# A change to a kernel

A Trainium2 kernel in raw Bass. Each change is traced through the code before it is run; then its result is given, and at the end why.

## The inputs

From the reference program:

~~~python
D_MODEL = 1024
BATCH = 1
SEQ = 256
DEPTH = 1
DEC_BATCH = 8
DEC_SEQ = 8
PAST_LEN = 2048
PAGE_SIZE = 128
HG_W = D_MODEL // 2
HG_DK = 128
HG_DV = 128
HG_H = HG_W // HG_DK
HG_CHUNK = 64
RW_W = D_MODEL - HG_W
RW_N = 64
RW_H = RW_W // RW_N
RW_DECAY_LORA = 64
RW_A_LORA = 64
RW_G_LORA = 128
HG_COLS = 2 * HG_H * HG_DK + 2 * HG_H * HG_DV
RW_COLS = 3 * RW_W + RW_DECAY_LORA + RW_A_LORA + RW_G_LORA
MIX_W = HG_H * HG_DV + RW_W
N_EXPERTS = 32
TOP_K = 4
D_FF = D_MODEL
SWIGLU_LIMIT = 7.0
SWIGLU_ALPHA = 1.702
MOE_BLOCK = 128
NORM_EPS = 1e-6
RW_GN_EPS = 64e-5
kernel_name = "hymba_style_hgrn2_rwkv7_moe_step"
F32 = jnp.float32
_drawn_inputs = setup_inputs
def setup_inputs(seed: int = 0) -> dict:
    key = jax.random.key(seed)
    keys = jax.random.split(key, 32)
    ks = iter([keys[j] for j in range(32)])
    def nrm(shape, s):
        return jax.random.normal(next(ks), shape, F32) * s
    L = DEPTH
    return {
        "x_prompt": nrm((BATCH, SEQ, D_MODEL), 1.0),
        "x_sample": nrm((DEC_BATCH, DEC_SEQ, D_MODEL), 1.0),
        "state_hgrn": nrm((L, DEC_BATCH, HG_H, HG_DK, HG_DV), 0.5),
        "state_rwkv": nrm((L, DEC_BATCH, RW_H, RW_N, RW_N), 0.2),
        "state_shift": nrm((L, DEC_BATCH, D_MODEL), 1.0),
        "norm_mix": 1.0 + nrm((L, D_MODEL), 0.05),
        "w_in": nrm((L, D_MODEL, HG_COLS + RW_COLS), D_MODEL ** -0.5),
        "lb_logits": nrm((L + 1, HG_H * HG_DK), 1.0),
        "hg_norm_w": 1.0 + nrm((L, HG_DV), 0.05),
        "rw_mu": jax.random.uniform(next(ks), (L, RW_COLS), F32, 0.0, 1.0),
        "rw_w0": nrm((L, RW_W), 0.5),
        "rw_w2": nrm((L, RW_DECAY_LORA, RW_W), 0.1),
        "rw_a0": nrm((L, RW_W), 0.1),
        "rw_a2": nrm((L, RW_A_LORA, RW_W), 0.1),
        "rw_g2": nrm((L, RW_G_LORA, RW_W), RW_G_LORA ** -0.5),
        "rw_k_k": 0.85 + nrm((L, RW_W), 0.05),
        "rw_k_a": 1.0 + nrm((L, RW_W), 0.05),
        "rw_r_k": nrm((L, RW_H, RW_N), 0.1),
        "rw_lnx_w": 1.0 + nrm((L, RW_W), 0.05),
        "rw_lnx_b": nrm((L, RW_W), 0.01),
        "w_out": nrm((L, MIX_W, D_MODEL), MIX_W ** -0.5),
        "norm_ffn": 1.0 + nrm((L, D_MODEL), 0.05),
        "w_router": nrm((L, D_MODEL, N_EXPERTS), D_MODEL ** -0.5),
        "b_router": nrm((L, N_EXPERTS), 0.01),
        "w_gate_up": nrm((L, N_EXPERTS, D_MODEL, 2 * D_FF), D_MODEL ** -0.5),
        "b_gate_up": nrm((L, N_EXPERTS, 2 * D_FF), 0.01),
        "w_down": nrm((L, N_EXPERTS, D_FF, D_MODEL), D_FF ** -0.5),
        "b_down": nrm((L, N_EXPERTS, D_MODEL), 0.01),
        "norm_final": 1.0 + nrm((D_MODEL,), 0.05),
    }
def setup_inputs(seed=0):
    import zlib
    import numpy as np
    out = dict(_drawn_inputs(seed))
    spreads = {}
    factors = {'rw_k_k': 3.363, 'b_gate_up': 8.0, 'b_down': 8.0}
    for name, (base, spread) in spreads.items():
        noise = np.random.default_rng([zlib.crc32(name.encode()), seed]).standard_normal(out[name].shape)
        drawn = base * np.exp(spread * noise) if base else spread * noise
        out[name] = __import__('jax').numpy.asarray(drawn.astype(out[name].dtype))
    for name, factor in factors.items():
        out[name] = (out[name] * factor).astype(out[name].dtype)
    return out
~~~

## The kernel

This version passes the check below. Parts that the changes do not touch are left out, as marked.

~~~python
import math
from contextlib import ExitStack
import concourse.bass as bass
# ... lines 4 to 9 stand in the diff
ACT = mybir.ActivationFunctionType
AX = mybir.AxisListType
DM = 1024
KT = DM // P
NP_, NS, TS = 256, 8, 8
NT = NP_ + NS * TS
NTP = NT + NS
TOFF, TN = [0, 128, 256], [128, 128, 64]
HGH, RWH, RN = 4, 8, 64
WIN = 3840
WORDER = [5, 7, 4, 6, 1, 0, 2, 3]
NE, TOPK, DFF = 32, 4, 1024
# ... lines 22 to 27 stand in the diff
LEVELS = [1, 2, 4, 8, 16, 32, 64]
FAR = 4096.0
PR = {}
# ... lines 31 to 44 left out
def psum_units():
    u = []
    def add(stage, n):
        k = sum(1 for s, _ in u if s == stage)
        u.extend((stage, k + i) for i in range(n))
# ... lines 50 to 92 left out
    add("pst", 1)
    add("sout", 4)
    add("mean", 4)
# ... lines 96 to 105 stand in the diff
def build(nc, A, O):
    ctx = ExitStack()
    with ctx:
        def sb(name, shape, dt=F32):
            return ctx.enter_context(nc.sbuf_tensor(name, shape, dt))
        sems = {}
        def S(name):
# ... lines 113 to 119 stand in the diff
        def over(at, n):
            return ring[:, OV + at:OV + at + n]
        W5 = HGH * NT
        mix = sb("mix", [P, 13 * W5])
# ... lines 124 to 133 left out
        ident = sb("ident", [P, P])
# ... lines 135 to 145 left out
        iota = sb("iota", [P, (NBLK + 2) * CAP])
# ... lines 147 to 155 left out
        junk = hTb[:, DM:2 * DM]
        w2a2 = sb("w2a2", [P, NE * 16])
        bgu = w2a2
# ... lines 159 to 169 left out
        banks = [ctx.enter_context(nc.psum_tensor(f"bank{i}", [P, 512], F32)) for i in range(8)]
        def U(stage, k):
            return UPOS[stage, k - 1] + 1
# ... lines 173 to 208 left out
        acc = mix[:, W5:W5 + KT * NT].rearrange("p (c t) -> p c t", t=NT)
# ... lines 210 to 216 left out
        hot = sb("hot", [P, NE])
        msk = sb("msk", [P, 3, NE])
        gate = sb("gate", [P, 3, NE + 2])
# ... lines 220 to 239 stand in the diff
        def rep(ap, n):
            return ap.unsqueeze(1).broadcast_to([ap.shape[0], n, ap.shape[1]])
        def npair(h_):
            return NT if h_ <= 4 else NP_
        NPAIR = NE // 2
        block = ctx.enter_context(nc.Block())
        @block.sync
        def _(sync):
            def load(dst, src, name):
                sync.dma_start(dst, src).then_inc(S(name), 16)
# ... lines 250 to 266 left out
            for n, g in enumerate(WORDER):
                if n >= 6:
                    last = max(i for i, (_, m, _) in enumerate(PROJ) if m == n - 6)
                    sync.wait_ge(S("unit_filled"), U("proj", last + 1))
# ... lines 271 to 276 left out
            sync.wait_ge(S("unit_filled"), U("proj", PPOS[4 * WORDER[5] + 3] + 1))
            load(hs0, A["state_hgrn"][0].rearrange("b h k v -> k b h v"), "hs0_in")
            sync.wait_ge(S("unit_filled"), U("proj", 30))
# ... lines 280 to 288 left out
            sync.wait_ge(S("unit_filled"), U("send", 4))
            load(h[:, 0, :], xp[0, 0:P, :], "xres_in")
            load(h[:, 1, :], xp[0, P:2 * P, :], "xres_in")
            load(h[0:64, 2, :], xs.rearrange("b t d -> (b t) d"), "xres_in")
# ... lines 293 to 335 stand in the diff
                dst = (O[0][0, P * tile:P * tile + P, :] if tile < 2 else O[1].rearrange("b t d -> (b t) d"))
                sync.dma_start(dst, yrow[0:TN[tile], tile, :]).then_inc(S("y_out"), 16)
            sync.wait_ge(S("y_out"), 48)
        @block.gpsimd
        def _(pool):
# ... lines 341 to 365 left out
            def select(out, in_, pattern, base, ch):
                link(g.affine_select(out=out, in_=in_, compare_op=ALU.is_ge, fill=0.0, base=base, pattern=pattern,
                                     channel_multiplier=ch))
# ... lines 369 to 451 left out
            ors = O[6][0].rearrange("(b c) h v k -> c v b h k", c=2)
            for c in range(2):
# ... lines 454 to 459 stand in the diff
        @block.tensor
        def _(pe):
            mm = nc.tensor.matmul
            def free(stage, i):
                n_ = UPOS[stage, i]
                if n_ >= 8:
                    s, k = UNITS[n_ - 8]
                    pe.wait_ge(S(f"{s}_ready"), k + 1)
                return banks[n_ % 8]
            def filled(ins, stage):
                ins.then_inc(S("unit_filled"), 1)
# ... lines 471 to 483 left out
            def proj(n0, n1):
                for n_ in range(n0, n1):
# ... lines 486 to 488 left out
                    b_ = free("proj", n_)
                    w = slot(chunk % 6).rearrange("p (c n) -> p c n", c=KT)
                    nn = NTP if j >= 16 else NT
                    for c in range(KT):
                        last_ = mm(b_[:, 0:nn], w[:, c, P * k:P * k + P], hT[:, c, 0:nn], start=(c == 0), stop=(c == KT - 1))
# ... lines 494 to 715 left out
                    b = free("U", 2 * tile + p)
# ... lines 717 to 747 left out
                        b = free("S", 2 * tile + p)
# ... lines 749 to 784 left out
            pe.wait_ge(S("mixer_done"), 1)
            pe.wait_ge(S("mix_hg"), 1)
            for i in range(2):
                pe.wait_ge(S(f"ring{i}"), 48)
            for tile in range(3):
                for half in range(2):
                    b = free("xo", 2 * tile + half)
                    tn, to = TN[tile], TOFF[tile]
                    for c in range(KT):
                        lhs = (hq if c < 4 else yy)[:, c % 4, to:to + tn]
                        o = (c % 4) * DM + 512 * half
# ... lines 796 to 806 stand in the diff
                for tile in range(3):
                    tn = TN[tile]
                    last = nc.tensor.transpose(b[:, P * tile:P * tile + tn], h2[0:tn, tile, P * c:P * c + P], ident[0:tn, 0:tn])
                filled(last, "h2T")
            pe.wait_ge(S("h2T_ready"), KT)
# ... lines 812 to 820 left out
            for tile in range(3):
                tn = TN[tile]
                for e_ in range(tile):
                    mm(b[0:tn, NE * tile:NE * tile + NE], ones[:, 0:tn], msk[:, e_, :], start=(e_ == 0), stop=False)
                mm(b[0:tn, NE * tile:NE * tile + NE], strict[0:tn, 0:tn], msk[0:tn, tile, :], start=(tile == 0), stop=True)
            for tile in range(3):
# ... lines 827 to 833 stand in the diff
                    for tile_ in range(3):
                        tn_ = TN[tile_]
# ... lines 836 to 919 stand in the diff
                tn, to = TN[tile], TOFF[tile]
                for c in range(KT):
                    last = nc.tensor.transpose(banks[2 * tile + c // 4][0:tn, P * (c % 4):P * (c % 4) + P],
                                               acc[:, c, to:to + tn], ident[:, :])
                last.then_inc(S("acc_turned"), 1)
        @block.scalar
        def _(act):
            a = nc.scalar.activation
            cp = nc.scalar.copy
            def wait_filled(stage, i):
                act.wait_ge(S("unit_filled"), U(stage, i + 1))
                return bank(stage, i)
            def ready(ins, stage):
                ins.then_inc(S(f"{stage}_ready"), 1)
            def norms(k, src, rows=(P, P, 64)):
                for tile_ in range(3):
# ... lines 936 to 938 left out
                    act.wait_ge(S("ssq"), 3 * k + tile_ + 1)
# ... lines 940 to 947 left out
            for n, (j, _, _) in enumerate(PROJ):
                b = wait_filled("proj", n)
                if 12 <= j < 16 or j < 4:
                    if n >= 2:
                        act.wait_ge(S("raw_used"), nraw - 1)
                    dst = hq if j < 4 else hg
# ... lines 954 to 1000 left out
            for tile in range(3):
                tn, to = TN[tile], TOFF[tile]
                src = wait_filled("ho", tile)[:, 0:4 * tn].rearrange("p (j t) -> p j t", t=tn)
# ... lines 1004 to 1026 left out
            act.wait_ge(S("unit_filled"), U("mW", 28))
# ... lines 1028 to 1042 left out
            ready(cp(pout[:, :], wait_filled("pst", 0)[0:64, :]), "pst")
            for q in range(4):
                ready(cp(sout[:, q].rearrange("p j k -> p (j k)"), wait_filled("sout", q)[:, :]), "sout")
            act.wait_ge(S("yc_ready"), 4)
            for j in range(4):
                a(ra[:, j, :], yy[:, j, :], ACT.Square).then_inc(S("ysq"), 1)
            b = wait_filled("var", 0)
            a(nrm[:, 2, 0:16], b[:, 0:16], ACT.Sqrt, scale=1.0 / RN, bias=epst[:, 1:2])
# ... lines 1051 to 1097 stand in the diff
        @block.vector
        def _(dve):
            v = nc.vector
# ... lines 1101 to 1107 left out
            def wait_filled(stage, i):
                dve.wait_ge(S("unit_filled"), U(stage, i + 1))
                return bank(stage, i)
            def norm(k, src, dst, name):
                dve.wait_ge(S("rms"), k + 1)
                link(v.reciprocal(st[:, 3 * k:3 * k + 3], st[:, 3 * k:3 * k + 3]))
                for tile_ in range(3):
                    r_ = TN[tile_]
                    last_ = v.scalar_tensor_tensor(out=dst[0:r_, tile_, :], in0=src[0:r_, tile_, :],
# ... lines 1117 to 1136 left out
            for n_, (j, _, _) in enumerate(PROJ):
                dve.wait_ge(S("proj_ready"), n_ + 1)
                if j < 4 or 12 <= j < 16:
                    dst = hq[:, j, :] if j < 4 else hg[:, j - 12, :]
# ... lines 1141 to 1327 left out
                    b = wait_filled("S", 2 * tile + p)
# ... lines 1329 to 1346 left out
            for j in range(4):
# ... lines 1348 to 1352 left out
                for q in range(4):
                    o = s0t[:, q, j]
                    ins = v.tensor_tensor(o, o, bc(pc[:, j, 2 + 2 * q:4 + 2 * q], RN), ALU.mult)
                signal(ins, "send_ready")
            dve.wait_ge(S("Y_ready"), 6)
            for j in range(4):
                b = wait_filled("mean", j)
                ins = v.tensor_tensor(yy[:, j, :], yy[:, j, :], b[:, 0:NT], ALU.subtract)
# ... lines 1361 to 1368 left out
            for j in range(4):
                b = wait_filled("varb", j)
                ins = v.tensor_tensor(yy[:, j, :], yy[:, j, :], b[:, 0:NT], ALU.mult)
# ... lines 1372 to 1375 left out
            v.tensor_tensor(yy[:, :, :], yy[:, :, :], rg[:, :, :], ALU.mult).then_inc(S("mixer_done"), 1)
            dve.wait_ge(S("xres_in"), 48)
            for x in range(6):
                tn, tile, half = TN[x // 2], x // 2, x % 2
                b = wait_filled("xo", x)
                o = h[0:tn, tile, 512 * half:512 * half + 512]
                signal(v.tensor_tensor(o, o, b[0:tn, :], ALU.add), "xo_ready")
            dve.wait_ge(S("xo_ready"), 6)
# ... lines 1384 to 1390 stand in the diff
            b = wait_filled("logit", 0)
            dve.wait_ge(S("router_in"), 32)
            for tile in range(3):
                tn = TN[tile]
                ins = v.tensor_tensor(lgt[0:tn, tile, :], b[0:tn, NE * tile:NE * tile + NE], brow[0:tn, :], ALU.add)
# ... lines 1396 to 1421 left out
            b = wait_filled("rank", 0)
# ... lines 1423 to 1427 left out
            v.tensor_reduce(flag[0:1, 0:1], b[0:1, 96:96 + NE], AX.X, ALU.max).then_inc(S("rank_ready"), 1)
            dve.wait_ge(S("rank_ready"), 1)
            link(v.tensor_scalar(flag[0:1, 1:2], flag[0:1, 0:1], CAP + 0.5, None, ALU.is_gt))
            v.tensor_copy(flagi[0:1, 0:1], flag[0:1, 1:2]).then_inc(S("flag_ready"), 1)
            def select(k):
                for tile_ in range(3):
                    tn_ = TN[tile_]
                    for s in range(2):
                        last_ = v.tensor_scalar(sel[0:tn_, tile_, CAP * s:CAP * s + CAP],
# ... lines 1437 to 1510 stand in the diff
                tn = TN[tile]
                dve.wait_ge(S("acc_turned"), tile + 1)
                for i in range(2):
                    o = h[0:tn, tile, 512 * i:512 * i + 512]
                    ins = v.tensor_tensor(o, o, banks[2 * tile + i][0:tn, :], ALU.add)
# ... lines 1516 to 1523 left out
def kernel(**inputs):
# ... lines 1525 to 1530 left out
    for name in _INS:
        a = _np.ascontiguousarray(inputs[name])
        arrays[f"in_{name}"] = a
        ins[name] = nc.dram_tensor(f"in_{name}", a.shape, _mybir.dt.from_np(a.dtype), kind="ExternalInput").ap()
# ... lines 1535 to 1538 left out
~~~

## The check

Each version is built for the chip and then run in the instruction-level simulator with its race detector on. The run must end, and the outputs must be finite and agree with the reference within bounds. A version can fail by a data race, a semaphore race, a deadlock, NaN or inf, wrong values, a read of memory that it has not written, or a refusal by the build. The simulator fills memory that was never written with NaN and refuses most reads of bytes that still belong to an earlier tile.

## Change 1, to the kernel above

~~~diff
--- before.py
+++ after.py
@@ -4,6 +4,7 @@
 from concourse import mybir
 P = 128
 F32 = mybir.dt.float32
+F32R = mybir.dt.float32r
 I32 = mybir.dt.int32
 U32 = mybir.dt.uint32
 ALU = mybir.AluOpType
@@ -22,6 +23,13 @@
 CAP = 64
 NBLK = NT // CAP
 CHUNK = 4096
+NCOL = 512
+PIECE = KT // 2 * NCOL
+NW, NHI, NLO = 6, 4, 3
+NWR = 3
+GROUPS = [0, 2, 1, 3]
+NG = len(GROUPS) + DM // NCOL
+NPC = 2 * NG
 EPS, GN_EPS = 1e-6, 64e-5
 EDEC = math.exp(-0.5)
 LIMIT, ALPHA = 7.0, 1.702
@@ -96,10 +104,12 @@
     add("var", 1)
     add("varb", 4)
     add("xo", 6)
-    add("bias", 2)
+    add("bias", 1)
     add("h2T", KT)
     add("logit", 1)
     add("rank", 1)
+    add("gT", 1)
+    add("accb", KT)
     return u
 UNITS = psum_units()
 UPOS = {k: n for n, k in enumerate(UNITS)}
@@ -113,7 +123,16 @@
             if name not in sems:
                 sems[name] = ctx.enter_context(nc.semaphore(name))
             return sems[name]
-        ring = sb("ring", [P, 6 * CHUNK])
+        with nc.sbuf_tensor("ring", [P, 6 * CHUNK], F32, side="right") as ring:
+            pass
+        def later(name, n, dt):
+            return ctx.enter_context(nc.sbuf_tensor(name, [P, n], dt, side="right"))
+        gupb = later("gate_up_sums", 2 * NCOL, F32)
+        h1b = later("hidden_parts", KT * P, F32R)
+        xgb = later("token_parts", 2 * KT * P, F32R)
+        lob = later("low_parts", NLO * PIECE, F32R)
+        wrb = later("raw_pieces", NWR * PIECE, F32)
+        hib = later("high_parts", NHI * PIECE, F32R)
         def slot(i):
             return ring[:, i * CHUNK:(i + 1) * CHUNK]
         OV = 2 * CHUNK
@@ -220,20 +239,27 @@
         rnk = sb("rnk", [P, 3, NE + 2])
         flag = sb("flag", [P, 2])
         flagi = sb("flagi", [1, 1], I32)
-        bdn = sb("bdn", [P, NE * 8])
+        twin = sb("twin", [P, CAP])
         E0 = 3 * W5
-        brows = mix[:, E0:E0 + 768].rearrange("p (a d) -> p a d", d=P)
-        sel = mix[:, E0 + 768:E0 + 768 + 384].rearrange("p (a c) -> p a c", c=P)
-        selg = mix[:, E0 + 1152:E0 + 1536].rearrange("p (a c) -> p a c", c=P)
-        xgf = mix[:, E0 + 1536:E0 + 2560].rearrange("p (c s) -> p c s", s=P)
-        h1 = mix[:, E0 + 2560:E0 + 3584].rearrange("p (n c s) -> p n c s", n=2, s=CAP)
-        yt = mix[:, E0 + 3584:E0 + 4608].rearrange("p (c s) -> p c s", s=P)
-        ytk = mix[:, E0 + 4608:E0 + 5632]
-        scat = mix[:, E0 + 5632:E0 + 5952]
-        gg = mix[:, E0 + 5952:E0 + 6464].rearrange("p (c s) -> p c s", s=CAP)
-        sg = mix[:, E0 + 6464:E0 + 6976].rearrange("p (c s) -> p c s", s=CAP)
-        upv = mix[:, E0 + 6976:E0 + 7488].rearrange("p (c s) -> p c s", s=CAP)
-        assert E0 + 7488 <= 9 * W5
+        brows = mix[:, E0:E0 + 512].rearrange("p (a d) -> p a d", d=P)
+        bdr = mix[0:NE, E0 + 512:E0 + 1536]
+        sel = mix[:, E0 + 1536:E0 + 1920].rearrange("p (a c) -> p a c", c=P)
+        selg = mix[:, E0 + 1920:E0 + 2304].rearrange("p (a n s) -> p a n s", n=2, s=CAP)
+        scat = mix[:, E0 + 2304:E0 + 2624]
+        upv = mix[:, E0 + 2624:E0 + 3136].rearrange("p (c s) -> p c s", s=CAP)
+        gateT = mix[0:NE, E0 + 3136:E0 + 3456]
+        R0, X0 = E0 + 3456, 9 * W5 + 3 * DM
+        assert R0 + 2 * PIECE <= 9 * W5 and X0 + PIECE <= 13 * W5
+        gg = mix[:, 0:512].rearrange("p (c s) -> p c s", s=CAP)
+        sg = mix[:, 512:1024].rearrange("p (c s) -> p c s", s=CAP)
+        ytk = junk
+        def pieces(t, at, n):
+            return [t[:, at + PIECE * i:at + PIECE * (i + 1)].rearrange("p (c n) -> p c n", n=NCOL) for i in range(n)]
+        w32 = pieces(wrb, 0, NWR) + pieces(mix, R0, 2) + pieces(mix, X0, 1)
+        whi, wlo = pieces(hib, 0, NHI), pieces(lob, 0, NLO)
+        gup = gupb[:, :].rearrange("p (n d) -> p n d", n=2)
+        xg = xgb[:, :].rearrange("p (c b n s) -> p c b n s", c=KT, b=2, n=2)
+        h1 = h1b[:, :].rearrange("p (c n s) -> p c n s", n=2, s=CAP)
         yrow = ring[:, 0:3 * DM].rearrange("p (a d) -> p a d", d=DM)
         def bc(ap, n):
             return ap.unsqueeze(2).broadcast_to([ap.shape[0], ap.shape[1], n])
@@ -293,43 +319,44 @@
             sync.wait_ge(S("send_ready"), 4)
             sync.wait_ge(S("unit_filled"), U("sout", 4))
             bg = A["b_gate_up"][0].rearrange("e (c p) -> (e c) p", p=P)
-            bd = A["b_down"][0].rearrange("e (c p) -> (e c) p", p=P)
             load(brows[:, 0:4, :], bg.rearrange("(a q) p -> q a p", q=P), "brow_in")
-            load(brows[:, 4:6, :], bd.rearrange("(a q) p -> q a p", q=P), "brow_in")
+            load(bdr, A["b_down"][0], "brow_in")
             load(gain[:, :], A["norm_ffn"].broadcast_to([P, DM]), "gain2_in")
+            wgu = A["w_gate_up"][0].rearrange("e (c p) n -> p e c n", p=P)
+            wdn = A["w_down"][0].rearrange("e (c p) n -> p e c n", p=P)
+            def piece(e, i, n):
+                j, cs = i // 2, slice(4 * (i % 2), 4 * (i % 2) + 4)
+                if j < len(GROUPS):
+                    src = wgu[:, e, cs, NCOL * GROUPS[j]:NCOL * (GROUPS[j] + 1)]
+                else:
+                    j -= len(GROUPS)
+                    src = wdn[:, e, cs, NCOL * j:NCOL * (j + 1)]
+                load(w32[n], src, f"w{n}_in")
+            def expert(e, x):
+                for i in range(NPC):
+                    n = i % NW
+                    if isinstance(e, int) and e == 0 and i < NW:
+                        continue
+                    sync.wait_ge(S("lo_pool"), NPC * e + i - NW + 2)
+                    sync.wait_ge(S(f"w{n}_in"), 16)
+                    piece(x, i, n)
+            sync.wait_ge(S("mixer_done"), 1)
+            sync.wait_ge(S("rwkv_out"), 128)
+            for i in range(NW):
+                if i == NWR:
+                    sync.wait_ge(S("unit_filled"), U("xo", 6))
+                piece(0, i, i)
             sync.wait_ge(S("unit_filled"), U("logit", 1))
             load(gain[:, :], A["norm_final"].rearrange("(a d) -> a d", a=1).broadcast_to([P, DM]), "gain3_in")
-            wgu = A["w_gate_up"][0].rearrange("e (c p) n -> p e c n", p=P)
-            wdn = A["w_down"][0].rearrange("e (c p) n -> p e c n", p=P)
-            def expert(e, used, k):
-                for i in range(6):
-                    if used:
-                        sync.wait_ge(S(f"wt{i}"), 16)
-                        sync.wait_ge(S(f"used{i}"), k)
-                    if i < 4:
-                        src = wgu[:, e, 2 * i:2 * i + 2, :]
-                        dst = slot(i).rearrange("p (c n) -> p c n", n=2 * DFF)
-                    else:
-                        src = wdn[:, e, 4 * (i - 4):4 * (i - 4) + 4, :]
-                        dst = slot(i).rearrange("p (c n) -> p c n", n=DM)
-                    load(dst, src, f"wt{i}")
-            for i in (2, 3, 4, 5, 0, 1):
-                if i == 2:
-                    sync.wait_ge(S("mixer_done"), 1)
-                    sync.wait_ge(S("rwkv_out"), 128)
-                if i == 0:
-                    sync.wait_ge(S("unit_filled"), U("xo", 6))
-                if i < 4:
-                    load(slot(i).rearrange("p (c n) -> p c n", n=2 * DFF), wgu[:, 0, 2 * i:2 * i + 2, :], f"wt{i}")
-                else:
-                    load(slot(i).rearrange("p (c n) -> p c n", n=DM), wdn[:, 0, 4 * (i - 4):4 * (i - 4) + 4, :], f"wt{i}")
+            expert(0, 0)
             with sync.Fori(1, NE) as e:
-                expert(e, True, e)
+                expert(e, e)
             sync.wait_ge(S("flag_ready"), 1)
             over_ = sync.value_load(flagi[0:1, 0:1], min_val=0, max_val=1)
             with sync.If(over_ > 0):
-                with sync.Fori(NE, NE * NBLK) as n:
-                    expert(n & (NE - 1), True, n)
+                with sync.Fori(1, NBLK) as n:
+                    with sync.Fori(0, NE) as x:
+                        expert(n * NE + x, x)
             sync.nop()
             sync.wait_ge(S("y_done"), 3)
             for tile in range(3):
@@ -454,6 +481,24 @@
                 for q in range(4):
                     pool.dma_start(ors[c][:, q], sout[64 * c:64 * c + 64, q].rearrange("p j (h k) -> p (j h) k", h=2))\
                         .then_inc(S("rwkv_out"), 16)
+            def pair(k):
+                for i in range(2 * NPC):
+                    pool.wait_ge(S("hi_ready"), 2 * NPC * k + i + 1)
+                    if not (isinstance(k, int) and k == 0 and i < NLO):
+                        pool.wait_ge(S("w_used"), 2 * NPC * k + i - NLO + 1)
+                    if not (isinstance(k, int) and k == 0 and i == 0):
+                        pool.wait_ge(S("lo_ready"), 2 * NPC * k + i)
+                    g.tensor_tensor(wlo[i % NLO][:, 3, :], w32[i % NW][:, 3, :], whi[i % NHI][:, 3, :].bitcast(F32),
+                                    ALU.subtract).then_inc(S("lo_pool"), 1)
+            pair(0)
+            with pool.Fori(1, NPAIR) as k:
+                pair(k)
+            pool.wait_ge(S("flag_ready"), 1)
+            over_ = pool.value_load(flagi[0:1, 0:1], min_val=0, max_val=1)
+            with pool.If(over_ > 0):
+                with pool.Fori(NPAIR, NPAIR * NBLK) as k:
+                    pair(k)
+            pool.nop()
             pool.wait_ge(S("shift_out"), 16 * (NS + 1))
             pool.wait_ge(S("prompt_state_out"), 16)
             pool.wait_ge(S("rwkv_out"), 128)
@@ -796,11 +841,10 @@
                         last = mm(b[0:tn, :], lhs, slot(c // 4)[:, o:o + 512], start=(c == 0), stop=(c == KT - 1))
                     filled(last, "xo")
             pe.wait_ge(S("brow_in"), 32)
-            for i, k in enumerate((4, 2)):
-                b = free("bias", i)
-                for a in range(k):
-                    last = nc.tensor.transpose(b[:, P * a:P * a + P], brows[:, 4 * i + a, :], ident[:, :])
-                filled(last, "bias")
+            b = free("bias", 0)
+            for a in range(4):
+                last = nc.tensor.transpose(b[:, P * a:P * a + P], brows[:, a, :], ident[:, :])
+            filled(last, "bias")
             pe.wait_ge(S("h_done"), 2)
             for c in range(KT):
                 b = free("h2T", c)
@@ -827,7 +871,17 @@
                 tn = TN[tile]
                 last = mm(b[0:1, 96:96 + NE], ones[0:tn, 0:1], msk[0:tn, tile, :], start=(tile == 0), stop=(tile == 2))
             filled(last, "rank")
-            bG, bU, bX, bS, bD, bY = banks[0], banks[1], banks[2:4], banks[4], banks[5], banks[6:8]
+            b = free("gT", 0)
+            for tile in range(3):
+                tn = TN[tile]
+                last = nc.tensor.transpose(b[0:NE, TOFF[tile]:TOFF[tile] + tn], gate[0:tn, tile, 0:NE], ident[0:tn, 0:tn])
+            filled(last, "gT")
+            pe.wait_ge(S("gT_ready"), 1)
+            pe.wait_ge(S("twin_ready"), 1)
+            for c in range(KT):
+                b = free("accb", c)
+                filled(mm(b[:, 0:NT], bdr[:, P * c:P * c + P], gateT[:, :], start=True, stop=True), "accb")
+            stream, bG, bU, bX, bY = banks[0:2], banks[2], banks[3], banks[4:6], banks[6:8]
             def gather(k, half):
                 pe.wait_ge(S("sel_ready"), k + 1)
                 for c in range(4 * half, 4 * half + 4):
@@ -836,84 +890,85 @@
                         last_ = mm(bX[c // 4][:, P * (c % 4):P * (c % 4) + P], h2[0:tn_, tile_, P * c:P * c + P],
                                    sel[0:tn_, tile_, :], start=(tile_ == 0), stop=(tile_ == 2))
                 last_.then_inc(S("gathered"), 1)
-            def up(k, ab, before):
-                e = k * 2 + ab
-                pe.wait_ge(S("xg_ready"), k + 1)
+            def product(e, i, lhs):
+                j = (i % NPC) // 2
+                pe.wait_ge(S("lo_ready"), e * NPC + i % NPC + 1)
+                pe.wait_ge(S("lo_pool"), e * NPC + i % NPC + 1)
+                if i % 2 == 0 and not (isinstance(e, int) and e * NG + j < 2):
+                    pe.wait_ge(S("group_read"), e * NG + j - 1)
+                for q in range(4):
+                    c = 4 * (i % 2) + q
+                    mm(stream[j % 2][:, :], lhs(c), whi[i % NHI][:, q, :],
+                       start=(c == 0), stop=False)
+                    last_ = mm(stream[j % 2][:, :], lhs(c), wlo[i % NLO][:, q, :],
+                               start=False, stop=(c == KT - 1))
+                last_.then_inc(S("w_used"), 1)
+            def combine(e, j):
+                pe.wait_ge(S("group_read"), e * NG + j + 1)
                 pe.wait_ge(S("gu_read"), 2 * e)
-                for c in range(KT):
-                    if c % 2 == 0:
-                        pe.wait_ge(S(f"wt{c // 2}"), (e + 1) * 16)
-                    w = slot(c // 2)
-                    for j in range(16):
-                        o = (c % 2) * 2 * DFF + P * j
-                        last_ = mm((bG, bU)[j // 8][:, CAP * (j % 8):CAP * (j % 8) + CAP], w[:, o:o + P],
-                                   xgv(c, ab),
-                                   start=(c == 0 and j % 8 == 0), stop=(c == KT - 1), skip_group_check=True)
-                    if c % 2 == 1:
-                        last_.then_inc(S(f"used{c // 2}"), 1)
-                    if before and c == 1:
-                        turn(k - 1)
-                    if before and 3 <= c <= 6:
-                        scatter(k - 1, 2 * (c - 3))
-            def down(k, ab):
-                e = k * 2 + ab
-                pe.wait_ge(S("y_read"), e)
-                for c in range(KT):
-                    if c % 4 == 0:
-                        pe.wait_ge(S("h1_ready"), 2 * e + c // 4 + 1)
-                        pe.wait_ge(S(f"wt{4 + c // 4}"), (e + 1) * 16)
-                    for d in range(KT):
-                        o = (c % 4) * DM + P * d
-                        last_ = mm(bD[:, CAP * d:CAP * d + CAP], slot(4 + c // 4)[:, o:o + P], h1[:, ab, c, :],
-                                   start=(c == 0 and d == 0), stop=(c == KT - 1), skip_group_check=True)
-                    if c % 4 == 3:
-                        last_.then_inc(S(f"used{4 + c // 4}"), 1)
-            def turn(k):
-                pe.wait_ge(S("selg_ready"), k + 1)
-                pe.wait_ge(S("scat_ready"), k)
+                for q in range(4):
+                    o = CAP * (4 * (j // 2) + q)
+                    last_ = mm((bG, bU)[j % 2][:, o:o + CAP], gup[:, j % 2, P * q:P * q + P], twin[:, :], start=True, stop=True)
+                last_.then_inc(S("combined"), 1)
+            def turn(e):
+                pe.wait_ge(S("selg_ready"), e + 1)
+                pe.wait_ge(S("acc_added"), 8 * e)
                 for tile_ in range(3):
                     tn_ = TN[tile_]
-                    last_ = nc.tensor.transpose(bS[:, TOFF[tile_]:TOFF[tile_] + tn_], selg[0:tn_, tile_, :], ident[0:tn_, 0:tn_])
+                    last_ = nc.tensor.transpose(bY[0][:, TOFF[tile_]:TOFF[tile_] + tn_],
+                                                selg[0:tn_, tile_, :, :].rearrange("p n s -> p (n s)"), ident[0:tn_, 0:tn_])
                 last_.then_inc(S("selg_turned"), 1)
-                pe.wait_ge(S("y_read"), 2 * k + 2)
-                pe.wait_ge(S("acc_added"), 8 * k)
-                for c in range(KT):
-                    last_ = nc.tensor.transpose(bY[c // 4][:, P * (c % 4):P * (c % 4) + P], yt[:, c, :], ident[:, :])
-                last_.then_inc(S("y_turned"), 1)
-            def scatter(k, c0):
-                pe.wait_ge(S("ytk_ready"), k + 1)
+            def scatter(e, c0):
+                if c0 == 0:
+                    pe.wait_ge(S("scat_ready"), e + 1)
+                    pe.wait_ge(S("group_read"), (e + 1) * NG)
                 for c in (c0, c0 + 1):
-                    if c >= 2:
-                        pe.wait_ge(S("acc_added"), 8 * k + c - 1)
+                    if c:
+                        pe.wait_ge(S("acc_added"), 8 * e + c - 1)
                     mm(bY[c % 2][:, 0:NT], ytk[:, P * c:P * c + P], scat[:, :], start=True, stop=True)\
                         .then_inc(S("scattered"), 1)
-            def pair(k, before):
-                up(k, 0, before)
-                gather(k + 1, 0)
-                down(k, 0)
-                up(k, 1, False)
-                gather(k + 1, 1)
-                down(k, 1)
-            def finish(k):
-                turn(k)
+            def pair(k, before, last):
+                for ab in range(2):
+                    e = k * 2 + ab
+                    def tokens_(c):
+                        return xg[:, c, ab, :, :].rearrange("p n s -> p (n s)")
+                    def hidden(c):
+                        return h1b[:, P * c:P * c + P]
+                    for i in range(2 * len(GROUPS)):
+                        if i == 0 and ab == 0:
+                            pe.wait_ge(S("xg_ready"), k + 1)
+                        product(e, NPC * ab + i, tokens_)
+                        if i in (2, 4, 6):
+                            combine(e, i // 2 - 1)
+                        if before or ab:
+                            if i == 0:
+                                turn(e - 1)
+                            if i >= 4:
+                                scatter(e - 1, 2 * (i - 4))
+                    gather(k + 1, ab)
+                    combine(e, 3)
+                    for i in range(2 * len(GROUPS), NPC):
+                        pe.wait_ge(S("h1_ready"), 2 * e + i % 2 + 1)
+                        product(e, NPC * ab + i, hidden)
+            def finish(e):
+                turn(e)
                 for c0 in range(0, KT, 2):
-                    scatter(k, c0)
-            def xgv(c, ab):
-                return xgf[:, c, CAP * ab:CAP * ab + CAP]
-            for s, k in (("h2T", KT), ("logit", 1), ("rank", 1), ("bias", 2)):
+                    scatter(e, c0)
+            for s, k in (("h2T", KT), ("logit", 1), ("rank", 1), ("bias", 1), ("accb", KT)):
                 pe.wait_ge(S(f"{s}_ready"), k)
             gather(0, 0)
             gather(0, 1)
-            pair(0, False)
-            with pe.Fori(1, NPAIR) as k:
-                pair(k, True)
-            finish(NPAIR - 1)
+            def blocks(k0, k1):
+                pair(k0, False, False)
+                with pe.Fori(k0 + 1, k1 - 1) as k:
+                    pair(k, True, False)
+                pair(k1 - 1, True, True)
+                finish(2 * k1 - 1)
+            blocks(0, NPAIR)
             pe.wait_ge(S("flag_ready"), 1)
             over_ = pe.value_load(flagi[0:1, 0:1], min_val=0, max_val=1)
             with pe.If(over_ > 0):
-                with pe.Fori(NPAIR, NPAIR * NBLK) as k:
-                    pair(k, False)
-                    finish(k)
+                blocks(NPAIR, NPAIR * NBLK)
             pe.nop()
             pe.wait_ge(S("acc_done"), 1)
             for tile in range(3):
@@ -1051,47 +1106,79 @@
             ready(a(nrm[0:64, 2, 16:24], b[0:64, 16:24], ACT.Sqrt, scale=1.0 / RN, bias=epst[0:64, 1:2]), "var")
             act.wait_ge(S("unit_filled"), U("bias", 1))
             ready(cp(bgu[:, :], bank("bias", 0)[:, :]), "bias")
-            ready(cp(bdn[:, :], wait_filled("bias", 1)[:, 0:256]), "bias")
             act.wait_ge(S("xres_done"), 6)
             norms(1, h)
             act.wait_ge(S("top_ready"), 3)
             for tile in range(3):
                 tn = TN[tile]
                 a(gat[0:tn, tile, 0:4], gat[0:tn, tile, 0:4], ACT.Exp).then_inc(S("top_exp"), 1)
-            def xg_out(k):
+            ready(cp(gateT[:, :], wait_filled("gT", 0)[0:NE, 0:NT]), "gT")
+            for c in range(KT):
+                ready(cp(acc[:, c, :], wait_filled("accb", c)[:, 0:NT]), "accb")
+            def high(k, i):
+                q = 2 * NPC * k + i
+                act.wait_ge(S(f"w{i % NW}_in"), 16 * (2 * NPC // NW * k + i // NW + 1))
+                if not (isinstance(q, int) and q < NHI):
+                    act.wait_ge(S("w_used"), q - NHI + 1)
+                cp(whi[i % NHI], w32[i % NW]).then_inc(S("hi_ready"), 1)
+            def tokens_high(k):
                 for i in range(2):
                     act.wait_ge(S("gathered"), 2 * k + i + 1)
-                    last_ = cp(xgf[:, 4 * i:4 * i + 4, :], banks[2 + i][:, :].rearrange("p (c s) -> p c s", s=P))
-                last_.then_inc(S("xg_ready"), 1)
-            def pair(k, before):
-                if before:
-                    finish(k - 1)
+                    for ab in range(2):
+                        b_ = banks[4 + i][:, :].rearrange("p (c b s) -> p c b s", b=2, s=CAP)[:, :, ab, :]
+                        last_ = cp(xg[:, 4 * i:4 * i + 4, ab, 0, :], b_)
+                last_.then_inc(S("xg_high"), 1)
+            def group_out(e, j):
+                act.wait_ge(S("w_used"), e * NPC + 2 * j + 2)
+                if j < len(GROUPS):
+                    if not (isinstance(e, int) and e * 4 + j < 2):
+                        act.wait_ge(S("combined"), e * 4 + j - 1)
+                    dst = gup[:, j % 2, :]
+                else:
+                    act.wait_ge(S("scattered"), 8 * e)
+                    dst = ytk[:, NCOL * (j - 4):NCOL * (j - 3)]
+                cp(dst, banks[j % 2][:, :]).then_inc(S("group_read"), 1)
+            def sigmoid(e, i):
+                act.wait_ge(S("gate_ready"), 2 * e + i + 1)
+                a(sg[:, 4 * i:4 * i + 4, :], gg[:, 4 * i:4 * i + 4, :], ACT.Sigmoid, scale=ALPHA).then_inc(S("sig_ready"), 1)
+            def gates_out(e):
+                act.wait_ge(S("selg_turned"), e + 1)
+                act.wait_ge(S("scattered"), 8 * e)
+                cp(scat[:, :], banks[6][:, 0:NT]).then_inc(S("scat_ready"), 1)
+            def pair(k, before, last):
                 for ab in range(2):
-                    for i in range(2):
-                        cs = slice(4 * i, 4 * i + 4)
-                        act.wait_ge(S("gate_ready"), 2 * (k * 2 + ab) + i + 1)
-                        a(sg[:, cs, :], gg[:, cs, :], ACT.Sigmoid, scale=ALPHA).then_inc(S("sig_ready"), 1)
-                act.wait_ge(S("used3"), 2 * k + 2)
-                xg_out(k + 1)
-            def finish(k):
-                act.wait_ge(S("selg_turned"), k + 1)
-                act.wait_ge(S("scattered"), 8 * k)
-                cp(scat[:, :], banks[4][:, 0:NT]).then_inc(S("scat_ready"), 1)
-                act.wait_ge(S("y_turned"), k + 1)
-                for i in range(2):
-                    last_ = cp(ytk[:, 512 * i:512 * i + 512], banks[6 + i][:, :])
-                last_.then_inc(S("ytk_ready"), 1)
-            xg_out(0)
-            pair(0, False)
-            with act.Fori(1, NPAIR) as k:
-                pair(k, True)
-            finish(NPAIR - 1)
+                    e = k * 2 + ab
+                    for i in range(NPC):
+                        if (before or ab) and i == 0:
+                            group_out(e - 1, NG - 1)
+                        if (before or ab) and i == 1:
+                            gates_out(e - 1)
+                        if i in (2, 4, 6, 8, 10):
+                            group_out(e, i // 2 - 1)
+                        if i == 5:
+                            sigmoid(e, 0)
+                        ahead = NPC * ab + i + NHI - 1
+                        if not last or ahead < 2 * NPC:
+                            high(k, ahead)
+                        if i == 8:
+                            sigmoid(e, 1)
+                        if i == 9 and ab:
+                            tokens_high(k + 1)
+            def blocks(k0, k1):
+                for i in range(NHI - 1):
+                    high(k0, i)
+                pair(k0, False, False)
+                with act.Fori(k0 + 1, k1 - 1) as k:
+                    pair(k, True, False)
+                pair(k1 - 1, True, True)
+                group_out(2 * k1 - 1, NG - 1)
+                gates_out(2 * k1 - 1)
+            tokens_high(0)
+            blocks(0, NPAIR)
             act.wait_ge(S("flag_ready"), 1)
             over_ = act.value_load(flagi[0:1, 0:1], min_val=0, max_val=1)
             with act.If(over_ > 0):
-                with act.Fori(NPAIR, NPAIR * NBLK) as k:
-                    pair(k, False)
-                    finish(k)
+                blocks(NPAIR, NPAIR * NBLK)
             act.nop()
             act.wait_ge(S("yres_done"), 3)
             norms(2, h)
@@ -1384,7 +1471,7 @@
             v.memset(st[0:1, 14:15], 0.0).then_inc(S("xres_done"), 6)
             dve.wait_ge(S("gain2_in"), 16)
             norm(1, h, h2, "h_done")
-            v.memset(acc[:, :, :], 0.0).then_inc(S("acc_zero"), 1)
+            v.tensor_tensor(twin[:, :], ident[:, 0:CAP], ident[:, CAP:P], ALU.add).then_inc(S("twin_ready"), 1)
             for c in range(KT):
                 b = wait_filled("h2T", c)
                 signal(v.tensor_copy(hT[:, c, 0:NT], b[:, 0:NT]), "h2T_ready")
@@ -1437,74 +1524,98 @@
                                                 iota[0:tn_, bass.ds((k >> 4) * CAP, CAP)],
                                                 rnk[0:tn_, tile_, bass.ds((k & (NPAIR - 1)) * 2 + s, 1)], None, ALU.is_equal)
                 signal(last_, "sel_ready")
-            def select_gates(k):
-                dve.wait_ge(S("selg_turned"), k)
+            def select_gates(e):
+                dve.wait_ge(S("selg_turned"), e)
+                x = e & (NE - 1)
                 for tile_ in range(3):
                     tn_ = TN[tile_]
-                    for s in range(2):
-                        ei = (k & (NPAIR - 1)) * 2 + s
-                        last_ = v.tensor_scalar(selg[0:tn_, tile_, CAP * s:CAP * s + CAP],
-                                                iota[0:tn_, bass.ds((k >> 4) * CAP, CAP)],
-                                                rnk[0:tn_, tile_, bass.ds(ei, 1)], gate[0:tn_, tile_, bass.ds(ei, 1)],
-                                                ALU.is_equal, ALU.mult)
+                    last_ = v.tensor_scalar(selg[0:tn_, tile_, :, :], rep(iota[0:tn_, bass.ds((e >> 5) * CAP, CAP)], 2),
+                                            rnk[0:tn_, tile_, bass.ds(x, 1)], gate[0:tn_, tile_, bass.ds(x, 1)],
+                                            ALU.is_equal, ALU.mult)
                 signal(last_, "selg_ready")
-            def swiglu(k, ab):
-                e = k * 2 + ab
+            def low(k, i):
+                dve.wait_ge(S("hi_ready"), 2 * NPC * k + i + 1)
+                if not (isinstance(k, int) and k == 0 and i < NLO):
+                    dve.wait_ge(S("w_used"), 2 * NPC * k + i - NLO + 1)
+                v.tensor_tensor(wlo[i % NLO][:, 0:3, :], w32[i % NW][:, 0:3, :], whi[i % NHI][:, 0:3, :].bitcast(F32),
+                                ALU.subtract).then_inc(S("lo_ready"), 1)
+            def tokens_low(k):
+                dve.wait_ge(S("xg_high"), k + 1)
+                for i in range(2):
+                    for ab in range(2):
+                        b_ = banks[4 + i][:, :].rearrange("p (c b s) -> p c b s", b=2, s=CAP)[:, :, ab, :]
+                        last_ = v.tensor_tensor(xg[:, 4 * i:4 * i + 4, ab, 1, :], b_,
+                                                xg[:, 4 * i:4 * i + 4, ab, 0, :].bitcast(F32), ALU.subtract)
+                last_.then_inc(S("xg_ready"), 1)
+            def swiglu(e, i):
                 ex = e & (NE - 1)
-                dve.wait_ge(S("used3"), e + 1)
-                for i in range(2):
-                    cs, n = slice(4 * i, 4 * i + 4), 2 * e + i
-                    bs = slice(4 * i * CAP, 4 * (i + 1) * CAP)
-                    dve.wait_ge(S("h1_ready"), n)
-                    v.tensor_tensor(gg[:, cs, :], banks[0][:, bs].rearrange("p (c s) -> p c s", s=CAP),
-                                    bc(bgu[:, bass.ds(ex * 16 + 4 * i, 4)], CAP), ALU.add).then_inc(S("g1"), 1)
-                    v.tensor_tensor(upv[:, cs, :], banks[1][:, bs].rearrange("p (c s) -> p c s", s=CAP),
-                                    bc(bgu[:, bass.ds(ex * 16 + 8 + 4 * i, 4)], CAP), ALU.add).then_inc(S("gu_read"), 1)
-                    dve.wait_ge(S("g1"), n + 1)
-                    v.tensor_scalar(gg[:, cs, :], gg[:, cs, :], LIMIT, None, ALU.min).then_inc(S("gate_ready"), 1)
-                    dve.wait_ge(S("gu_read"), n + 1)
-                    v.tensor_scalar(upv[:, cs, :], upv[:, cs, :], LIMIT, -LIMIT, ALU.min, ALU.max).then_inc(S("up_clip"), 1)
-                    dve.wait_ge(S("sig_ready"), n + 1)
-                    dve.wait_ge(S("gate_ready"), n + 1)
-                    v.tensor_tensor(gg[:, cs, :], gg[:, cs, :], sg[:, cs, :], ALU.mult).then_inc(S("glu_done"), 1)
-                    dve.wait_ge(S("glu_done"), n + 1)
-                    dve.wait_ge(S("up_clip"), n + 1)
-                    v.scalar_tensor_tensor(out=h1[:, ab, cs, :], in0=upv[:, cs, :], scalar=1.0, in1=gg[:, cs, :],
-                                           op0=ALU.add, op1=ALU.mult).then_inc(S("h1_ready"), 1)
-            def output(k, ab):
-                e = k * 2 + ab
-                dve.wait_ge(S("used5"), e + 1)
-                if ab == 0:
-                    dve.wait_ge(S("y_turned"), k)
-                v.tensor_tensor(yt[:, :, CAP * ab:CAP * ab + CAP], banks[5][:, :].rearrange("p (c s) -> p c s", s=CAP),
-                                bc(bdn[:, bass.ds((e & (NE - 1)) * 8, 8)], CAP), ALU.add).then_inc(S("y_read"), 1)
-            def finish(k):
-                for c in range(KT):
-                    dve.wait_ge(S("scattered"), 8 * k + c + 1)
+                cs, n = slice(4 * i, 4 * i + 4), 2 * e + i
+                bs = slice(4 * i * CAP, 4 * (i + 1) * CAP)
+                dve.wait_ge(S("combined"), 4 * e + 2 * (i + 1))
+                dve.wait_ge(S("h1_ready"), n)
+                v.tensor_tensor(gg[:, cs, :], banks[2][:, bs].rearrange("p (c s) -> p c s", s=CAP),
+                                bc(bgu[:, bass.ds(ex * 16 + 4 * i, 4)], CAP), ALU.add).then_inc(S("g1"), 1)
+                v.tensor_tensor(upv[:, cs, :], banks[3][:, bs].rearrange("p (c s) -> p c s", s=CAP),
+                                bc(bgu[:, bass.ds(ex * 16 + 8 + 4 * i, 4)], CAP), ALU.add).then_inc(S("gu_read"), 1)
+                dve.wait_ge(S("g1"), n + 1)
+                v.tensor_scalar(gg[:, cs, :], gg[:, cs, :], LIMIT, None, ALU.min).then_inc(S("gate_ready"), 1)
+                dve.wait_ge(S("gu_read"), n + 1)
+                v.tensor_scalar(upv[:, cs, :], upv[:, cs, :], LIMIT, -LIMIT, ALU.min, ALU.max).then_inc(S("up_clip"), 1)
+                dve.wait_ge(S("sig_ready"), n + 1)
+                dve.wait_ge(S("gate_ready"), n + 1)
+                v.tensor_tensor(gg[:, cs, :], gg[:, cs, :], sg[:, cs, :], ALU.mult).then_inc(S("glu_done"), 1)
+                dve.wait_ge(S("glu_done"), n + 1)
+                dve.wait_ge(S("up_clip"), n + 1)
+                v.scalar_tensor_tensor(out=gg[:, cs, :], in0=upv[:, cs, :], scalar=1.0, in1=gg[:, cs, :],
+                                       op0=ALU.add, op1=ALU.mult).then_inc(S("hidden"), 1)
+                dve.wait_ge(S("hidden"), n + 1)
+                if not (isinstance(e, int) and e == 0):
+                    dve.wait_ge(S("w_used"), e * NPC)
+                v.tensor_copy(h1[:, cs, 0, :], gg[:, cs, :]).then_inc(S("h1_high"), 1)
+                dve.wait_ge(S("h1_high"), n + 1)
+                v.tensor_tensor(h1[:, cs, 1, :], gg[:, cs, :], h1[:, cs, 0, :].bitcast(F32), ALU.subtract)\
+                    .then_inc(S("h1_ready"), 1)
+            def add_up(e, c0):
+                for c in (c0, c0 + 1):
+                    dve.wait_ge(S("scattered"), 8 * e + c + 1)
                     v.tensor_tensor(acc[:, c, :], acc[:, c, :], banks[6 + c % 2][:, 0:NT], ALU.add).then_inc(S("acc_added"), 1)
-            def pair(k, before):
-                if before:
-                    finish(k - 1)
-                swiglu(k, 0)
-                select_gates(k)
-                output(k, 0)
-                swiglu(k, 1)
-                dve.wait_ge(S("gathered"), 2 * k + 4)
-                select(k + 2)
-                output(k, 1)
-            dve.wait_ge(S("acc_zero"), 1)
+            def pair(k, before, last):
+                for ab in range(2):
+                    e = k * 2 + ab
+                    for i in range(NPC):
+                        ahead = NPC * ab + i + NHI - 2
+                        if not last or ahead < 2 * NPC:
+                            low(k, ahead)
+                        if i == 5:
+                            swiglu(e, 0)
+                        if (before or ab) and 5 <= i <= 8:
+                            add_up(e - 1, 2 * (i - 5))
+                        if i == 8:
+                            swiglu(e, 1)
+                        if i == 9:
+                            select_gates(e)
+                        if i == 9 and ab:
+                            dve.wait_ge(S("gathered"), 2 * k + 4)
+                            select(k + 2)
+                            tokens_low(k + 1)
+            def blocks(k0, k1):
+                for i in range(NHI - 2):
+                    low(k0, i)
+                pair(k0, False, False)
+                with dve.Fori(k0 + 1, k1 - 1) as k:
+                    pair(k, True, False)
+                pair(k1 - 1, True, True)
+                for c0 in range(0, KT, 2):
+                    add_up(2 * k1 - 1, c0)
             select(0)
             dve.wait_ge(S("gathered"), 2)
             select(1)
-            pair(0, False)
-            with dve.Fori(1, NPAIR) as k:
-                pair(k, True)
-            finish(NPAIR - 1)
+            tokens_low(0)
+            dve.wait_ge(S("accb_ready"), KT)
+            blocks(0, NPAIR)
             over_ = dve.value_load(flagi[0:1, 0:1], min_val=0, max_val=1)
             with dve.If(over_ > 0):
-                with dve.Fori(NPAIR, NPAIR * NBLK) as k:
-                    pair(k, False)
-                    finish(k)
+                blocks(NPAIR, NPAIR * NBLK)
             dve.nop()
             v.memset(st[0:1, 14:15], 0.0).then_inc(S("acc_done"), 1)
             for tile in range(3):
~~~

### Trace

1. Hunks in order.
- Constants: `F32R`; `NCOL=512`, `PIECE=2048`, `NW,NHI,NLO=6,4,3`, `NWR=3`, `NG=6`, `NPC=12`.
- `psum_units`: `bias` 1, new `gT` 1, `accb` 8.
- `ring` is freed at once on the right side; `gupb, h1b, xgb, lob, wrb, hib` are allocated over it.
- `mix` views are re-cut; `twin`, `bdr`, `gateT`, `w32`, `whi`, `wlo`, `xg` are new; `h1` moves to `h1b`; `ytk = junk`.
- Sync: pieces load on `w{n}_in`, gated by `lo_pool`.
- Pool: low part of column block 3, `lo_pool`.
- PE: `gT`, `accb`; `product`, `combine`, `turn`, `scatter`; stream banks 0-1, G/U 2-3, X 4-5, Y 6-7.
- ACT: `high`, `tokens_high`, `group_out`, `gates_out`.
- DVE: `twin`, `low`, `tokens_low`, `swiglu`, `add_up`; `acc_zero` is removed.

2. Space. The new tensors take 1024+1024+2048+6144+6144+8192 = 24576 words = `6*CHUNK`, so nothing grows. `W5=1280`, `R0=7296`, `R0+4096=11392<=11520`; `X0+2048=16640<=16640`. Both asserts hold. `acc` is 1280..3840 and `gg/sg` are 0..1024, disjoint.

3. Where does `wrb` lie in `ring`? Filling from the top puts it at words 8192..14336; filling from the bottom gives 10240..16384. Either way it misses slots 0 and 1, which the `xo` matmuls read, and its loads follow `mixer_done` and `rwkv_out` 128. The loads into `mix` follow `U("xo", 6)`. `hib` may cover slots 0-1, but `high` runs after the `accb` copies. The allocation direction is not printed.

4. Semaphore count. Removed: `wt0-5`, `used0-5`, `y_read`, `y_turned`, `ytk_ready`, `acc_zero` (16). Added: `w0-5_in`, `lo_pool`, `hi_ready`, `w_used`, `lo_ready`, `gT_ready`, `accb_ready`, `twin_ready`, `group_read`, `combined`, `xg_high`, `hidden`, `h1_high` (18). The net is +2; the base total is in lines left out.

5. Reload of `w32[n]`. For piece q=12e+i, sync waits `lo_pool >= q-4`, so Pool pieces 0..q-5 are done. Pool piece q-5 waited `lo_ready >= q-5` (DVE piece q-6 done) and `hi_ready >= q-4` (ACT piece q-5 done). All three readers of piece q-6 are covered. For the last piece, q=383, sync needs 379; Pool makes 384, and piece 378 needs only loads up to 378. No cycle arises.

6. `w{n}_in` counts. Each slot gets 2 loads per expert and 4 per pair; `high` waits `16*(4k + i//6 + 1)`. For k=0, i=6 that is 32, the second load; for i=26, slot 2, it is 16*(4k+5), the first load of the next pair. The next load of a slot follows the `high` of the previous one (step 5), so one DMA per semaphore is in flight. The literal 16 in `expert` is stale, yet the chain through `lo_pool` orders it.

7. `whi`, `wlo`. `high(q)` waits `w_used >= q-3` before overwriting slot q%4. `low` and Pool wait `w_used >= q-2` for slot q%3. `product(q)` waits `lo_ready` and `lo_pool >= q+1`, so DVE and Pool have finished with `whi` of q-4 as well. With 24%4 = 24%3 = 0, lookahead indices 24..26 map onto the next pair's slots. Totals per block: ACT 3+24·15+21 = 384, DVE 2+360+22 = 384.

8. Stream banks. `product` at even i waits `group_read >= 6e+j-1`, so group 6e+j-2, on the same bank, has been copied out. `group_out(e,j)` waits `w_used >= 12e+2j+2` and, for `gup`, `combined >= 4e+j-1`. `combine` waits `group_read >= 6e+j+1` and `gu_read >= 2e`.

9. Banks 2-3: does `combine(e,2)` write bank 2 while `swiglu(e,0)` reads it? `swiglu(e,0)` waits `combined >= 4e+2` and is issued after `low(7)`. `combine(e,2)` follows `product(6)`, whose wait `lo_ready >= 12e+7` is reached by `low(6)` at DVE i=4, before `swiglu(e,0)`. Its own waits are `group_read >= 6e+3` and `gu_read >= 2e`; the latter covers only expert e-1.

10. The path through ACT. `group_read >= 6e+3` comes from `group_out(e,2)` at ACT i=6. ACT at i=5 ran `sigmoid(e,0)`, which waited `gate_ready >= 2e+1`. That increment follows `dve.wait_ge(S("g1"), n+1)`, so the read of bank 2 is complete. This closes the question of step 9 for bank 2.

11. Bank 3. `combine(e,3)` writes `bU[:,256:512]`; `swiglu(e,0)` reads `banks[3][:,0:256]` and increments `gu_read`. `gate_ready` does not pass through a wait on `gu_read`. But `product(7)` precedes `combine(e,3)` and waits `lo_ready >= 12e+8`, which is `low(7)`, issued before `swiglu`. The remaining wait, `group_read >= 6e+4`, is `group_out(e,3)` at ACT i=8, after `sigmoid(e,0)`, whose `gate_ready` comes from a DVE instruction issued after the bank 3 read. The Trainium skill, PSUM — Partial Sum Buffer, calls the VectorE queue strict FIFO and names disjoint columns of one bank as a collision. The order here rests on that FIFO alone, with no wait on `gu_read >= 2e+1`.

12. Banks 4-5. `gather(k+1,0)` writes bank 4 after `xg_ready >= k+1`, so the reads of pair k are done. `tokens_high(k+1)` at ab=1, i=9 overwrites `xg`; it waits `gathered >= 2k+3`, which is `gather(k+1,0)`, issued before the ab=1 products. ACT has however passed `group_out(e,3)` at i=8, waiting `w_used >= 12e+8`, so all `xg` reads are done. `tokens_low` follows `xg_high`.

13. Banks 6-7. `turn(e)` waits `acc_added >= 8e`. `scatter` c=0 waits `scat_ready` and `group_read >= 6(e+1)`. c=2 waits `8e+1`, freeing bank 6. `ytk` is rewritten after `scattered >= 8e`. For `add_up` at DVE i=5 the scatters c=0,1 follow `product(4)`. Scatter c=2 follows `product(5)` and needs `add_up(0)`, behind `swiglu(e,0)`, which needs `combine(e,1)` and the sigmoid at ACT i=5; ACT's `high(7)` at i=4 needs `w_used>=4`. All are reachable.

14. Deadlock at i=8. DVE `low(10)` needs `high(10)` (ACT i=7, `w_used>=7`) and `w_used>=8`. `swiglu(e,1)` needs `combine(e,3)` and the sigmoid after `high(11)`, `w_used>=8`. `product(8)` needs `h1_ready 2e+1` and `group_read 6e+3`. Scatter c=6,7 needs `acc_added 8e'+6`, from DVE i=7, behind `low(9)`, `w_used>=7`. Each wait is met.

15. Values. `GROUPS` orders gate0, up0, gate1, up1; `combine` places them at `(bG,bU)[j%2]`, column block `j//2`, and `twin` sums rows s and s+64. `selg` is doubled, so the scatter sums high and low rows. `acc` starts as `bdrᵀ·gateT`, the gated `b_down`. This needs `gate` zero off the top four, which lies in lines left out. The `gT` transposes read `gate` with no printed wait; lines 812-820 are left out. First products on banks 0-1 follow `accb_ready` 8, and DVE waits the same before `add_up`.

16. Operands. `F32R` is written by ACT, DVE and Pool and read through `bitcast(F32)`; DMAs land only in F32 tensors. The Trainium skill does not say whether these engines may write that dtype. `yrow` is read under the freed name `ring`, and its writer is in lines 1516-1523.

17. Weighing. No certain deadlock, count error or layout error was found. Possible faults, in order: the `gate` read of step 15, the bank 3 order of step 11, the `F32R` writes. The riskiest new access is the reload of `w32[n]`, closed by `sync.wait_ge(S("lo_pool"), NPC * e + i - NW + 2)`. The forecast is a pass, with a data race the likeliest alternative.

Verdict before the run: it passes the check (chance of passing: 57 in 100).

### Result

The version passed the check.

## Why change 1 passed

A near version failed with a data race:

~~~text
RaceCondition: Single-core race (core 0)
WRITE(mix) without proper synchronization with prior op READ(mix) which is PE instruction #1362, but this WRITE is only synchronized with PE instructions through #1357. The current op is SDMA packets on HWDGE queue of SP (qSPDynamicHW) engines 0,1,2,3,4,5,6,7,8,9,10,11,12,13,14,15 (#48 on engine 0).
Prior Instruction I-3261 :  PE Matmult out=[dt.float32@bank5_set:[[512, 128], [1, 512]]] in=[dt.float32@ring_set+4096:[[24576, 128], [1, 512]], dt.float32@mix_set+7680:[[16640, 128], [1, 128]]] start_tensor_calc=False stop_tensor_calc=False tile_size=(128, 128) tile_position=(0, 0) 
[cut]
~~~

From that version to this one:

~~~diff
--- before.py
+++ after.py
@@ -333,26 +333,29 @@
                     src = wdn[:, e, cs, NCOL * j:NCOL * (j + 1)]
                 load(w32[n], src, f"w{n}_in")
-            def pair(k, first):
-                for i in range(2 * NPC):
+            def expert(e, x):
+                for i in range(NPC):
                     n = i % NW
-                    if first and i < NW:
+                    if isinstance(e, int) and e == 0 and i < NW:
                         continue
+                    sync.wait_ge(S("lo_pool"), NPC * e + i - NW + 2)
                     sync.wait_ge(S(f"w{n}_in"), 16)
-                    sync.wait_ge(S("lo_pool"), 2 * NPC * k + i - NW + 2)
-                    piece((k & (NPAIR - 1)) * 2 + i // NPC, i % NPC, n)
+                    piece(x, i, n)
             sync.wait_ge(S("mixer_done"), 1)
             sync.wait_ge(S("rwkv_out"), 128)
             for i in range(NW):
+                if i == NWR:
+                    sync.wait_ge(S("unit_filled"), U("xo", 6))
                 piece(0, i, i)
             sync.wait_ge(S("unit_filled"), U("logit", 1))
             load(gain[:, :], A["norm_final"].rearrange("(a d) -> a d", a=1).broadcast_to([P, DM]), "gain3_in")
-            pair(0, True)
-            with sync.Fori(1, NPAIR) as k:
-                pair(k, False)
+            expert(0, 0)
+            with sync.Fori(1, NE) as e:
+                expert(e, e)
             sync.wait_ge(S("flag_ready"), 1)
             over_ = sync.value_load(flagi[0:1, 0:1], min_val=0, max_val=1)
             with sync.If(over_ > 0):
-                with sync.Fori(NPAIR, NPAIR * NBLK) as k:
-                    pair(k, False)
+                with sync.Fori(1, NBLK) as n:
+                    with sync.Fori(0, NE) as x:
+                        expert(n * NE + x, x)
             sync.nop()
             sync.wait_ge(S("y_done"), 3)
~~~

The tightest place is the first fill of the weight pieces. `w32[3]`, `w32[4]` and `w32[5]` are cut from `mix`: words 7296..9344, 9344..11392 and 14592..16640. The `xo` matmuls still read their stationary operand `lhs` from `mix`.

The near version issued all six `piece(0, i, i)` after only `mixer_done` and `rwkv_out` 128. PE starts `xo` on the same `mixer_done`, so nothing ordered the loads against it. The message shows a DMA from SP writing `mix` against I-3261, which reads `ring_set+4096` (`slot(1)`, so c >= 4) and `mix_set+7680`. That operand is likely `yy[:, 0, 0:128]`, whose definition is not printed. Word 7680 lies inside `w32[3]` and in no other piece, and the two versions differ only in how SP issues the pieces, so the write is piece 3.

This version adds `if i == NWR: sync.wait_ge(S("unit_filled"), U("xo", 6))`, so pieces 3 to 5 are issued only after all six `xo` units are filled. Pieces 0 to 2 go to `wrb`, outside slots 0 and 1. The original kernel loaded its experts into `ring` and put the same wait before `i == 0`.

The rule is in the message and in the Trainium skill, "DMA: Bandwidth & Descriptors": DMA engines do not wait on semaphores, so the wait must sit on the issuing sequencer before dispatch.

The trace in hindsight. Step 11 is false in part: the bank 3 order rests on the FIFO alone only for the first expert of a block. For every later expert, `scatter(e - 1, 2)` precedes `combine(e, 3)` on PE and waits `acc_added >= 8(e-1)+1`, which `add_up` raises after `swiglu(e, 0)` has passed `dve.wait_ge(S("gu_read"), n + 1)`. Step 3 decided it with "The loads into `mix` follow `U("xo", 6)`". It did not work out that `w32[3]` covers bytes that `xo` reads, and step 17 ranked the later reload as the riskiest access instead.

Steps 4 (base semaphore total), 15 (`gate` contents and its wait) and 16 (the writer of `yrow`) rested on lines left out.

The pass settles, for the build and simulator, the `F32R` writes, the `gate` read before `gT`, and the bank 3 order of step 11. For the first expert of a block that order still has no wait on `gu_read >= 2e+1`; on the chip it is not run.

To carry over. When a change cuts new DMA destinations out of a shared scratch tensor, compute their word ranges and find the last earlier-phase reader of those words, matmul stationary operands included. When that reader is a compute instruction, such as a matmul, the issuing queue must wait on its completion before the first load, not only before the reloads.
